# A change to a kernel

A Trainium2 kernel in raw Bass. Each change is traced through the code before it is run; then its result is given, and at the end why.

## The inputs

From the reference program:

~~~python
D_MODEL = 1024
BATCH = 1
SEQ = 256
DEPTH = 2
HEAD_DIM = 64
GROUP_HEADS = 4
GROUP_WIDTH = GROUP_HEADS * HEAD_DIM
N_GROUPS = 4
MIX_WIDTH = N_GROUPS * GROUP_WIDTH
ROPE_THETA = 10000.0
EPS = 1e-6
Q_BLOCK = 128
NEG = -1e30
MLA_Q_RANK = 192
MLA_KV_RANK = 128
MLA_NOPE = 64
MLA_ROPE = 32
MLA_V = 64
MLA_QK = MLA_NOPE + MLA_ROPE
SWA_KV_HEADS = 2
WINDOW = 128
MOBA_BLOCK = 256
MOBA_TOPK = 3
D_FF = 2816
CONV_WIDTH = 3
PLE_DIM = 256
SB_COLS = 3 * GROUP_WIDTH
MLA_COLS = MLA_Q_RANK + MLA_KV_RANK + MLA_ROPE
SWA_COLS = GROUP_WIDTH + 2 * SWA_KV_HEADS * HEAD_DIM
MOBA_COLS = 3 * GROUP_WIDTH
OFF_SB = 0
OFF_MLA = OFF_SB + SB_COLS
OFF_SWA = OFF_MLA + MLA_COLS
OFF_MOBA = OFF_SWA + SWA_COLS
N_IN = OFF_MOBA + MOBA_COLS
kernel_name = 'hybrid_parallel_head_groups_block'
_drawn_inputs = setup_inputs
def setup_inputs(seed: int = 0) -> dict:
    key = jax.random.key(seed)
    ks = jax.random.split(key, 32)
    f32 = jnp.float32
    def nrm(k, shape, fan_in):
        return jax.random.normal(k, shape, f32) * (fan_in ** -0.5)
    def gain(k, shape):
        return 1.0 + 0.05 * jax.random.normal(k, shape, f32)
    L = DEPTH
    return {
        'x': jax.random.normal(ks[0], (BATCH, SEQ, D_MODEL), f32),
        'p': jax.random.normal(ks[1], (DEPTH, BATCH, SEQ, PLE_DIM), f32),
        'positions': jnp.tile(jnp.arange(SEQ, dtype=jnp.int32)[None, :], (BATCH, 1)),
        'attn_norm': gain(ks[2], (L, D_MODEL)),
        'w_in': nrm(ks[3], (L, D_MODEL, N_IN), D_MODEL),
        'mla_q_norm': gain(ks[4], (L, MLA_Q_RANK)),
        'mla_w_uq': nrm(ks[5], (L, MLA_Q_RANK, GROUP_HEADS * MLA_QK), MLA_Q_RANK),
        'mla_kv_norm': gain(ks[6], (L, MLA_KV_RANK)),
        'mla_w_ukv': nrm(ks[7], (L, MLA_KV_RANK, GROUP_HEADS * (MLA_NOPE + MLA_V)), MLA_KV_RANK),
        'mla_q_gain': gain(ks[8], (L, MLA_QK)),
        'mla_k_gain': gain(ks[9], (L, MLA_QK)),
        'swa_q_gain': gain(ks[10], (L, HEAD_DIM)),
        'swa_k_gain': gain(ks[11], (L, HEAD_DIM)),
        'swa_sinks': 0.5 * jax.random.normal(ks[12], (L, GROUP_HEADS), f32),
        'moba_q_gain': gain(ks[13], (L, HEAD_DIM)),
        'moba_k_gain': gain(ks[14], (L, HEAD_DIM)),
        'group_norm': gain(ks[15], (L, MIX_WIDTH)),
        'w_o': nrm(ks[16], (L, MIX_WIDTH, D_MODEL), MIX_WIDTH * 2 * DEPTH),
        'ffn_norm': gain(ks[17], (L, D_MODEL)),
        'w_up': nrm(ks[18], (L, D_MODEL, 2 * D_FF), D_MODEL),
        'conv_w': nrm(ks[19], (L, CONV_WIDTH, 2 * D_FF), CONV_WIDTH),
        'conv_b': 0.01 * jax.random.normal(ks[20], (L, 2 * D_FF), f32),
        'w_down': nrm(ks[21], (L, D_FF, D_MODEL), D_FF * 2 * DEPTH),
        'ple_proj': nrm(ks[22], (L, PLE_DIM, D_MODEL), PLE_DIM * 2 * DEPTH),
        'ple_gate': nrm(ks[23], (L, D_MODEL, D_MODEL), D_MODEL),
    }
def setup_inputs(seed=0):
    import zlib
    import numpy as np
    out = dict(_drawn_inputs(seed))
    spreads = {}
    factors = {'mla_q_norm': 4.667,
     'mla_q_gain': 4.278,
     'mla_k_gain': 4.526,
     'swa_q_gain': 4.066,
     'swa_k_gain': 4.485,
     'swa_sinks': 64.0,
     'moba_q_gain': 4.8,
     'moba_k_gain': 4.567,
     'conv_b': 8.0}
    for name, (base, spread) in spreads.items():
        noise = np.random.default_rng([zlib.crc32(name.encode()), seed]).standard_normal(out[name].shape)
        drawn = base * np.exp(spread * noise) if base else spread * noise
        out[name] = __import__('jax').numpy.asarray(drawn.astype(out[name].dtype))
    for name, factor in factors.items():
        out[name] = (out[name] * factor).astype(out[name].dtype)
    return out
~~~

## The kernel

This version passes the check below. Parts that the changes do not touch are left out, as marked.

~~~python
from contextlib import ExitStack
import numpy as np
import concourse.bass as bass
from concourse import mybir
F32 = mybir.dt.float32
F32R = mybir.dt.float32r
BF16 = mybir.dt.bfloat16
I32 = mybir.dt.int32
ALU = mybir.AluOpType
ACT = mybir.ActivationFunctionType
AX = mybir.AxisListType
P = 128
D = 1024
SEQ = 256
DEPTH = 2
TT = SEQ // P
KT = D // P
# ... lines 18 to 21 left out
EPS = 1e-6
# ... lines 23 to 44 left out
DEEP = 6
# ... lines 46 to 74 left out
SLOT = 2048
UP_AT = 32
COLS = ([n * w for _, w, _, n in WIN_PARTS] + [n * D for _, n in WO_ROWS]
        + [SLOT] * (U_GATE - U_PROJ) + [n * D for _, n in GATE_ROWS])
# ... lines 79 to 83 left out
ST_X = _cols(8)
# ... lines 85 to 98 left out
PER_LAYER = {
    "x_squared": 8, "roots": 15, "mean_ready": 2, "up_first": 1, "hn_ready": 4, "xT_ready": 12, "hT_ready": 4, "roots_wide": 1, "row_root": 1,
    "xT_high": 12, "xT_low": 12, "pr_ready": 6, "squared": 7, "sums_ready": 4, "ssk_ready": 1,
    "lat_done": 2, "lat_T": 2, "cT_ready": 2, "mla_up": 2, "mla_up_ready": 4, "v_ready": 6,
    "mla_qk": 2, "mla_T": 2, "mT_ready": 4, "rrow_ready": 1, "up_high": 2, "up_low": 2, "cT_low": 2, "proj_high": 2, "proj_low": 2, "mla_high": 1, "mla_low": 1, "mla_a_high": 1, "mla_a_low": 1, "sbq_high": 1, "sbq_low": 1, "moba_qk": 1,
# ... lines 104 to 108 left out
    "wo_done": 3, "x_mid": 4, "low_copied": 2 * STEPS, "halves_summed": 2 * STEPS, "tap2": 4 * STEPS, "tap1": 4 * STEPS, "conv_done": 4 * STEPS,
# ... lines 110 to 121 left out
AT_START, AT_MIDDLE, AT_GATE = (4, 5, 6, 7), (0, 1, 2, 3), (4, 5, 6, 7)
PROJ_BANKS = (4, 6, 5, 7)
def part_heads(order, part):
    if part == 1:
# ... lines 126 to 132 stand in the diff
            return ctx.enter_context(nc.sbuf_tensor(name, shape, dt))
        def sem(name):
            return ctx.enter_context(nc.semaphore(name))
        with nc.sbuf_tensor("raw", [P, DEEP, SLOT], F32) as raw:
            pass
        wl = sb("wl", [P, DEEP, SLOT], F32R)
# ... lines 139 to 145 left out
        gcol = sb("gcol", [P, DEPTH, KT])
# ... lines 147 to 152 left out
        x = sb("x", [P, TT, D])
        with nc.sbuf_tensor("proj_h", [P, SLOT], F32R) as proj_h:
            pass
        hT = sb("hT", [P, KT, SEQ])
        hT_hl = sb("hT_hl", [P, KT * 2 * SEQ + UP_AT], F32R)
# ... lines 158 to 161 left out
        gT_h = sb("gT_h", [P, 2, 2, SEQ], F32R)
        gT_l = sb("gT_l", [P, 2, 2, SEQ], F32R)
        with nc.sbuf_tensor("g_late", [P, 2, STEPS - EARLY, 2, SEQ], F32R) as g_late:
            pass
        hn = sb("hn", [P, TT, D])
        lat = sb("lat", [P, 1280])
        with nc.sbuf_tensor("mT_r", [P, 2 * H * SEQ], F32R) as mT_r:
            pass
        mT = sb("mT", [P, 2, H, SEQ])
# ... lines 171 to 173 left out
        rot = sb("rot", [P, TT, 512])
        uq_h = sb("uq_h", [P, 2, H * QK], F32R)
        tmp = sb("tmp", [P, 1024])
        with nc.sbuf_tensor("pT_l", [P, 2, SEQ], F32R) as pT_l:
            pass
        pT = sb("pT", [P, 2, SEQ])
        pT_h = sb("pT_h", [P, 2, SEQ], F32R)
        ng = sb("ng", [P, 2 * D])
        with nc.sbuf_tensor("uq_l", [P, 2, H * QK], F32R) as uq_l:
            pass
        uq = sb("uq", [P, 2, H * QK])
        with nc.sbuf_tensor("ukv_l", [P, H * 2 * HD], F32R) as ukv_l:
# ... lines 186 to 188 left out
        qk_moba = sb("qk_moba", [P, H + 2, SEQ])
        qk_swa = sb("qk_swa", [P, H + 1, SEQ])
        qk_sb = sb("qk_sb", [P, H + 2, SEQ])
        pr = sb("pr", [P, 2, TT, 512])
        with nc.sbuf_tensor("pb_r", [P, 1536], F32R) as pb_r:
            pass
        pb = sb("pb", [P, 1536])
        with nc.sbuf_tensor("pt_r", [P, 1536], F32R) as pt_r:
# ... lines 197 to 200 left out
        rrow = sb("rrow", [P, SEQ])
        ident = sb("ident", [P, P])
        neg_ones = sb("neg_ones", [P, P])
# ... lines 204 to 207 left out
        pos_i = sb("pos_i", [P, TT], I32)
        pos_f = sb("pos_f", [P, TT])
        st = sb("st", [P, ST_ALL])
        ps = ctx.enter_context(nc.psum_tensor("ps", [P, 8, 512], F32))
        mk = hT[:].rearrange("p k n -> p (k n)")[:, 0:TT * H * QK].rearrange(
            "p (t h n) -> p t h n", t=TT, h=H)
        mq = lat[:, 0:768].rearrange("p (t h n) -> p t h n", t=TT, h=H)
# ... lines 215 to 217 left out
        oT = lat[:, 0:512]
        cT_h, cT_l = (a[:, 0:768].rearrange("p (k n) -> p k n", k=3) for a in (pb_r, pt_r))
# ... lines 220 to 224 left out
        hT_all, hU_all = (hT_hl[:, a:a + KT * 2 * SEQ].rearrange("p (k a n) -> p k a n", k=KT, a=2)
# ... lines 226 to 232 left out
        def mixed(high, g):
            return (gT_h if high else gT_l)[:, 0] if g == GROUP_ORDER[0] else (
                hT_h if high else hT_l)[:, 2 * g:2 * g + 2, :]
        cv = [pb[:, 0:1024].rearrange("p (a n) -> p a n", a=4),
# ... lines 237 to 248 stand in the diff
        consts_made = sem("consts_made")
        signs_made = sem("signs_made")
        rope_step, rope_arg, rope_sin = sem("rope_step"), sem("rope_arg"), sem("rope_sin")
        rope_done = sem("rope_done")
        dve_step, pool_step = sem("dve_step"), sem("pool_step")
        F = {name: sem(name) for name in PER_LAYER}
        block = ctx.enter_context(nc.Block())
        def load_small(eng, layer):
            eng.dma_start(sg[:, 0:S_ALL], small_gains[layer].partition_broadcast(P)
                          ).then_inc(F["sg_landed"], 16)
            eng.dma_start(uq[:, 0, :], w_uq[layer][0:P, :]).then_inc(F["uq_landed"], 16)
            for rows in (slice(0, QR - P), slice(QR - P, P)):
                eng.dma_start(uq[rows, 1, :], w_uq[layer][P:QR, :]).then_inc(F["uq2_landed"], 16)
            eng.dma_start(ukv[:], w_ukv[layer]).then_inc(F["ukv_landed"], 16)
        def before(layer):
            return {name: layer * count for name, count in PER_LAYER.items()}
        def quarter(i):
            t, half = divmod(i, 2)
            return t, slice(half * 512, (half + 1) * 512)
        def stat(a, n=1):
            return st[:, a:a + n]
        def per_head(ap, width):
            return ap.unsqueeze(2).broadcast_to([P, ap.shape[1], width])
# ... lines 272 to 274 left out
            n = len(WHOLE) + 1
            return layer * (UNITS - n) + (u + 1 - n if u >= U_FFN else HIGHS[u + 1])
        def lows(layer, u):
            return layer * LOWS[U_POOL] + LOWS[u + 1]
        def ffn_lows(layer, u):
# ... lines 280 to 287 stand in the diff
                    slot, k = u % DEEP, src.shape[1]
                    if layer or u >= DEEP:
                        sp.wait_ge(w_used, layer * UNITS + u - DEEP + 1 + RING)
                    sp.dma_start(raw[:, slot, 0:COLS[u]].rearrange("p (k n) -> p k n", k=k),
                                 src).then_inc(raw_landed[slot], 16)
                def rows(w, k, n):
                    return w[layer][k * P:(k + n) * P, :].rearrange("(k p) n -> p k n", p=P)
                def load_up(s, half):
                    w = w_up[layer].rearrange("(k p) n -> p k n", p=P)
                    c = s * 256 + half * DFF
# ... lines 298 to 307 stand in the diff
                        load_up(s, half)
                    if s == 2 and layer + 1 < DEPTH:
                        load_small(sp, layer + 1)
                for s in range(STEPS):
# ... lines 312 to 314 left out
            for i in range(4):
                t, c = quarter(i)
                sp.wait_ge(F["x_done"], 4 * (DEPTH - 1) + i + 1)
                sp.dma_start(out[0, t * P:(t + 1) * P, c], x[:, t, c]).then_inc(out_landed, 16)
            sp.wait_ge(out_landed, 16 * 4)
        @block.gpsimd
        def _(pool):
            for t, v in ((neg_half, -0.5), (ident, 0.0), (causal, 0.0), (above, 0.0),
                         (neg_tri, -1.0), (neg_ones, -1.0)):
# ... lines 324 to 342 left out
            def mean(a, n, width):
                return pool.tensor_scalar(stat(a, n), stat(a, n), 1.0 / width, EPS, ALU.mult,
                                          ALU.add)
            def inverse_root(a, n):
                return pool.tensor_tensor(stat(a + n, n), stat(a, n), neg_half[:, 0:n], ALU.pow)
            for layer in range(DEPTH):
                base = before(layer)
                def low(u, done=ffn_l_made):
                    slot, n = u % DEEP, COLS[u]
                    pool.wait_ge(h_made, highs(layer, u))
                    pool.tensor_tensor(wl[:, slot, 0:n], raw[:, slot, 0:n],
                                       w_high(u)[:, 0:n].bitcast(F32), ALU.subtract
                                       ).then_inc(done, 1)
# ... lines 356 to 361 stand in the diff
                                                   stat(ST_X + 2 * t + 1), ALU.add))
                        chained(mean(ST_X + 4 + t, 1, 1))
                    pool.tensor_tensor(stat(ST_X + 6 + t), stat(ST_X + 4 + t), neg_half[:, 0:1],
                                       ALU.pow).then_inc(F["roots"], 1)
# ... lines 366 to 369 left out
                def query_scale(rs, r, width):
                    pool.tensor_scalar(stat(rs, 8).rearrange("p (t h) -> p t h", t=TT), r,
                                       width ** -0.5, 0.0, ALU.mult, ALU.add
                                       ).then_inc(F["roots"], 1)
                def heads_root(a, kh, rs, n, group=None):
# ... lines 375 to 377 left out
                    sums, r = (stat(o, m).rearrange("p (t h) -> p t h", t=TT) for o in (a, a + m))
# ... lines 379 to 394 left out
                def make_tables():
                    for i, c in enumerate((S_SWAQ, S_SWAK, S_MOBAQ, S_MOBAK)):
                        def gain(a, n):
                            return sg[:, a:a + n].unsqueeze(1).broadcast_to([P, TT, n])
                        for o, table, g in (
# ... lines 400 to 402 left out
                            last = pool.tensor_tensor(o, table, g, ALU.mult)
# ... lines 404 to 413 left out
                ssk = stat(ST_M + 8, 8).rearrange("p (t h) -> p t h", t=TT)
                chained(pool.tensor_tensor(ssk, ssk, stat(ST_PE, 2).unsqueeze(2)
                                           .broadcast_to([P, TT, H]), ALU.add))
# ... lines 417 to 436 left out
        def _(act):
            act.dma_start(gcol[:], attn_cols).then_inc(gcol_landed, 16)
            def x_square(i):
                t, c = quarter(i)
                return act.activation(hn[:, t, c], x[:, t, c], ACT.Square, scale=D ** -0.5,
                                      accum_out=stat(ST_X + i))
            for layer in range(DEPTH):
# ... lines 444 to 458 left out
                def x_high(n, banks, quarters=range(4)):
                    for k in quarters:
                        t, half = divmod(k, 2)
                        c = slice(4 * half, 4 * half + 4), slice(t * P, (t + 1) * P)
                        if n == 0:
                            act.wait_ge(F["hT_ready"], base["hT_ready"] + k + 1)
                            src = hT[:, c[0], c[1]]
                        else:
                            act.wait_ge(F["xT_ready"], base["xT_ready"] + n + k + 1)
                            src = ps[:, banks[k], :].rearrange("p (k n) -> p k n", k=4)
                        act.activation((hU_h if n == 4 else hT_h)[:, c[0], c[1]], src, ACT.Copy
                                       ).then_inc(F["xT_high"], 1)
                def latent_high(a, unit, layer, name):
                    n = COLS[unit]
                    act.wait_ge(raw_landed[unit], (layer * (UNITS // DEEP) + 1) * 16)
                    act.activation(a[:, 0:n], raw[:, unit, 0:n], ACT.Copy).then_inc(F[name], 1)
                def copied(dst, src, ready, n, done, **kw):
# ... lines 476 to 479 left out
                    act.activation(dst, src, ACT.Copy, **kw).then_inc(F[done], 1)
                def rooted(dst, src, t, name, n, done):
# ... lines 482 to 485 left out
                    act.activation(dst, src, ACT.Identity, scale=stat(ST_X + 6 + t)
                                   ).then_inc(F[done], 1)
                def exps(g, rs, den, order=PAIRED, parts=range(PARTS)):
# ... lines 489 to 492 left out
                    for part in parts:
# ... lines 494 to 497 left out
                        for i, col in enumerate(cols):
                            c = PART_COLS[part].start + i * w
                            act.activation(pb[:, c:c + w],
                                           ps[:, PART_BANKS[part], i * w:(i + 1) * w], ACT.Exp,
                                           bias=stat(NB + col), scale=stat(rs + col),
                                           accum_out=stat(den + col)
# ... lines 504 to 508 left out
                def group_squares(n):
# ... lines 510 to 514 left out
                    for t in range(TT):
                        src = hn[:, t, c:c + GW] if n else ps[:, 3, t * GW:(t + 1) * GW]
                        act.activation(junk(t), src, ACT.Square,
                                       accum_out=stat(ST_G + 4 * n + t)
                                       ).then_inc(F["group_sq"], 1)
                def junk(t):
                    return lat[:, 768 + t * GW:768 + (t + 1) * GW]
# ... lines 522 to 524 left out
                           ps[:, 7, :].rearrange("p (k n) -> p k n", k=2),
                           "groups_T", n + 1, "mix_ready")
                if layer:
                    x_high(0, AT_START, (0, 1))
                    act.wait_ge(F["x_done"], 4 * layer)
# ... lines 530 to 541 stand in the diff
                    act.wait_ge(consts_made, 12)
                    for o, t in ((neg_tri_r, neg_tri), (neg_ones_r, neg_ones)):
                        act.activation(o[:], t[:], ACT.Copy).then_inc(signs_made, 1)
                if layer == 0:
                    act.wait_ge(rope_arg, 1)
                    for table, a in ((rope_s[:, :, 32:64], 0), (rope_c[:, :, 0:32], 64)):
                        act.activation(table, tmp[:, a:a + 64].rearrange("p (t n) -> p t n", t=TT),
                                       ACT.Sin).then_inc(rope_sin, 1)
                act.dma_start(pT[:], p_cols[layer]).then_inc(F["p_landed"], 16)
# ... lines 551 to 553 left out
                for t in range(TT):
                    rooted(pr[:, 0, t, 0:MLA_COLS], ps[:, t, 0:MLA_COLS], t, "unit", M_MLA_B,
                           "pr_ready")
                for t in range(TT):
                    act.wait_ge(F["pr_ready"], base["pr_ready"] + t + 1)
                    act.activation(rot[:, t, 0:MLA_COLS], pr[:, 0, t, 0:MLA_COLS], ACT.Square
# ... lines 560 to 571 left out
                act.dma_start(ng[:], norm_gains[layer, D:3 * D].partition_broadcast(P)
# ... lines 573 to 579 left out
                act.activation(rot[:, :, 0:H * QK], mq.rearrange("p t h n -> p t (h n)"),
                               ACT.Square).then_inc(F["squared"], 1)
                for t in range(TT):
                    act.activation(
                        tmp[:, t * 256:(t + 1) * 256].rearrange("p (h n) -> p h n", h=H),
                        mkv[:, t, :, 0:NOPE], ACT.Square).then_inc(F["squared"], 1)
# ... lines 586 to 593 left out
                for b in range(3):
                    c = slice(b * 512, (b + 1) * 512)
                    act.wait_ge(F["sb_abs"], base["sb_abs"] + b + 1)
                    act.activation(sb_e[:, c], sb_e[:, c], ACT.Exp, scale=-1.0
# ... lines 598 to 607 left out
                act.activation(rot[:], pr[:, 1], ACT.Square).then_inc(F["squared"], 1)
# ... lines 609 to 627 left out
                for t in range(TT):
                    rooted(pr[:, 1, t, 0:384], ps[:, SWA_BANKS[t], 0:384], t, "unit", M_SWA_B,
                           "pr_ready")
                    act.activation(v_swa[:, t, :], ps[:, SWA_BANKS[t], 384:512], ACT.Identity,
                                   scale=stat(ST_X + 6 + t)).then_inc(F["v_ready"], 1)
# ... lines 633 to 671 left out
                act.activation(stat(SNK, 8), stat(SNK, 8), ACT.Exp).then_inc(F["sink_exp"], 1)
# ... lines 673 to 681 left out
                for i in range(4):
                    act.wait_ge(F["x_mid"], base["x_mid"] + i + 1)
                    x_square(i).then_inc(F["x_squared"], 1)
# ... lines 685 to 696 left out
                def taps(s, half):
                    par, bank = s % 2, 4 * (1 - s % 2) + 2 * half
                    act.wait_ge(F["halves_summed"], base["halves_summed"] + 2 * s + half + 1)
                    for j in range(2):
                        f = s * 2 + half * FT + j
                        act.activation(cv[par][:, 2 * half + j, :], ps[:, bank + j, 0:SEQ],
                                       ACT.Identity, bias=conv[:, 3, f:f + 1],
                                       scale=conv[:, 2, f:f + 1]).then_inc(F["tap2"], 1)
# ... lines 705 to 737 left out
                for b in range(4):
# ... lines 739 to 745 left out
                    if layer + 1 < DEPTH and b:
                        act.wait_ge(F["x_done"], base["x_done"] + b)
                        x_square(b - 1).then_inc(F["x_squared"], 1)
        @block.tensor
        def _(pe):
            pe.sem_inc(w_used, RING)
# ... lines 752 to 756 left out
            for layer in range(DEPTH):
# ... lines 758 to 774 left out
                def project_tile(u, t, banks, col, quarters=None, part=None):
                    (slot, high), (_, w, k0, n) = unit(u), WIN_PARTS[u]
                    if quarters is not None:
                        pe.wait_ge(F["hT_ready"], base["hT_ready"] + 2 * t + quarters + 1)
                    for i in part or range(n):
                        k, c, tok = k0 + i, slice(i * w, (i + 1) * w), slice(t * P, (t + 1) * P)
                        o = ps[:, banks[t], col:col + w]
                        if u in WHOLE:
                            mm = pe.matmul(o, hT[:, k, tok], raw[:, slot, c], start=k == 0,
                                           stop=k == KT - 1, skip_group_check=True)
                        else:
                            mm = split_product(o, hT_h[:, k, tok], hT_l[:, k, tok],
                                               high[:, c], wl[:, slot, c], k == 0,
                                               k == KT - 1)
                    if t == TT - 1 and i == n - 1:
                        mm.then_inc(w_used, 1)
# ... lines 791 to 803 left out
                def x_T(src, banks, ready, quarters=range(4)):
                    for k in quarters:
                        t, half = divmod(k, 2)
                        if ready:
                            pe.wait_ge(F[ready[0]], base[ready[0]] + ready[1] + k + 1)
                        elif layer:
                            pe.wait_ge(F["x_done"], 4 * (layer - 1) + k + 1)
                        else:
                            pe.wait_ge(x_landed[t], 16)
                        for j in range(4):
                            c = (4 * half + j) * P
                            mm = pe.transpose(ps[:, banks[k], j * P:(j + 1) * P],
                                              src[:, t, c:c + P], ident[:])
                        mm.then_inc(F["xT_ready"], 1)
                def wide(u, n, k0, act_h, act_l, first, last, name=None):
                    slot, high = unit(u)
                    for b in range(4):
                        t, half = divmod(b, 2)
                        tok = slice(t * P, (t + 1) * P)
# ... lines 823 to 866 left out
                def half_scores(g, q, k, order):
# ... lines 868 to 871 left out
                    def tile_1(i):
                        h, j = order[i], i % 2
                        return pe.matmul(ps[:, 5 + i // 2, j * 256:(j + 1) * 256],
                                         q(h)[:, P:SEQ], k(h)[:, 0:SEQ], start=False, stop=True,
# ... lines 876 to 897 left out
                def pv(g, v, bank, order=PAIRED):
                    for part in range(PARTS):
# ... lines 900 to 910 left out
                        for k in range(TT):
                            for i in (part, part + 1):
                                c = PART_COLS[part].start + (i - part) * 256 + k * P
                                mm = pe.matmul(head_out(i, bank)[:, P:SEQ], v(order[i], k),
# ... lines 915 to 917 left out
                def o_turned(n, bank, order=PAIRED):
# ... lines 919 to 922 left out
                        for j in range(2):
                            mm = pe.transpose(o[:, :, j, :] if order == PAIRED else o[:, j],
                                              oT[:, j * 256 + t * P:j * 256 + (t + 1) * P],
                                              ident[:])
                    mm.then_inc(F["o_T"], 1)
                def latent_B(t, lows):
                    tok = slice(t * P, (t + 1) * P)
                    pe.wait_ge(F["mla_low"], base["mla_low"] + 1)
                    name = "xT_low" if lows else "xT_high"
                    pe.wait_ge(F[name], base[name] + 2 * t + 2)
                    for i in range(KT // 2):
                        k, c = KT // 2 + i, slice(i * MLA_COLS, (i + 1) * MLA_COLS)
                        o = ps[:, t, 0:MLA_COLS]
                        if lows:
                            mm = pe.matmul(o, hT_l[:, k, tok], pt_r[:, c], start=False,
                                           stop=k == KT - 1, skip_group_check=True)
                        else:
                            pe.matmul(o, hT_h[:, k, tok], pt_r[:, c], start=False, stop=False,
                                      skip_group_check=True)
                            pe.matmul(o, hT_h[:, k, tok], wl[:, M_MLA_B, c], start=False,
                                      stop=False, skip_group_check=True)
                    if lows and t == TT - 1:
                        mm.then_inc(w_used, 1)
                def latent_A(t, lows):
                    tok = slice(t * P, (t + 1) * P)
# ... lines 948 to 950 left out
                    for k in range(KT // 2):
                        o, c = ps[:, t, 0:MLA_COLS], slice(k * MLA_COLS, (k + 1) * MLA_COLS)
                        if lows:
                            mm = pe.matmul(o, hT_l[:, k, tok], pb_r[:, c], start=False,
                                           stop=False, skip_group_check=True)
                        else:
                            pe.matmul(o, hT_h[:, k, tok], pb_r[:, c], start=k == 0, stop=False,
                                      skip_group_check=True)
                            pe.matmul(o, hT_h[:, k, tok], mT_r[:, c], start=False, stop=False,
                                      skip_group_check=True)
# ... lines 961 to 972 stand in the diff
                    latent_B(0, False)
                    x_T(x, AT_START, None, quarters=(3,))
                    latent_B(0, True)
                    latent_A(1, False)
                    latent_B(1, False)
                    latent_A(1, True)
                    latent_B(1, True)
                pe.wait_ge(F["xT_low"], base["xT_low"] + 4)
                pe.wait_ge(F["sbq_low"], base["sbq_low"] + 1)
                project_T(M_SB_Q, 2, blocks=range(0, KT // 2), halves=True)
                project_T(M_SB_Q, 2, blocks=range(KT // 2, KT))
                pe.wait_ge(F["roots_wide"], base["roots_wide"] + 1)
                for t in range(TT):
                    mm = pe.transpose(ps[:, 7, 256 + t * P:256 + (t + 1) * P],
                                      tmp[:, 768 + t * P:768 + (t + 1) * P], ident[:])
                mm.then_inc(F["row_root"], 1)
                project_T(M_SB_K, 3, columns=(0,))
# ... lines 990 to 995 left out
                project_T(M_SB_K, 3, columns=(1,))
# ... lines 997 to 1001 left out
                for t in range(TT):
                    tok = slice(t * P, (t + 1) * P)
                    o = ps[:, 4 + 2 * t, 0:H * QK]
                    split_product(o, cT_h[:, 0, tok], cT_l[:, 0, tok], uq_h[:, 0, :],
                                  uq_l[:, 0, :], True, False)
                    pe.matmul(o, cT_h[:, 1, tok], uq_h[:, 1, :], start=False, stop=False,
                              skip_group_check=True)
                    pe.matmul(o, cT_h[:, 1, tok], uq_l[:, 1, :], start=False, stop=True,
                              skip_group_check=True)
                    split_product(ps[:, 5 + 2 * t, :], cT_h[:, 2, tok], cT_l[:, 2, tok],
# ... lines 1012 to 1097 left out
                def project_out(n, banks=range(4), blocks=None):
# ... lines 1099 to 1101 left out
                    for b in banks:
                        t, half = divmod(b, 2)
                        tok = slice(t * P, (t + 1) * P)
# ... lines 1105 to 1197 left out
                def project_p(n, blocks=range(2)):
                    slot, _ = unit(U_PROJ)
                    t, half = divmod(n, 2)
                    for k in blocks:
                        c = slice(k * D + half * 512, k * D + half * 512 + 512)
                        tok = slice(t * P, (t + 1) * P)
# ... lines 1204 to 1264 left out
                for t in range(TT):
                    tok = slice(t * P, (t + 1) * P)
# ... lines 1267 to 1284 left out
                def gate(n, t, half):
                    (k0, m), (slot, high), b = GATE_ROWS[n], unit(U_GATE + n), 2 * t + half
                    tok = slice(t * P, (t + 1) * P)
# ... lines 1288 to 1308 left out
        def _(dve):
            tt, stt, ts = dve.tensor_tensor, dve.scalar_tensor_tensor, dve.tensor_scalar
# ... lines 1311 to 1320 left out
            def rope_angles():
                dve.wait_ge(pos_landed, 16)
# ... lines 1323 to 1349 left out
            def turned(layer, k):
                base = before(layer)
                t, half = divmod(k, 2)
                dve.wait_ge(F["xT_ready"], base["xT_ready"] + k + 1)
                c = slice(4 * half, 4 * half + 4)
                tt(hT[:, c, t * P:(t + 1) * P],
                   ps[:, AT_START[k], :].rearrange("p (k n) -> p k n", k=4),
                   gcol[:, layer, c].unsqueeze(2).broadcast_to([P, 4, P]), ALU.mult
                   ).then_inc(F["hT_ready"], 1)
            for layer in range(DEPTH):
                base = before(layer)
                def x_mean(t):
                    dve.wait_ge(F["x_squared"], base["x_squared"] + 4 + 2 * t + 2)
                    stt(stat(ST_X + 4 + t), stat(ST_X + 2 * t), EPS, stat(ST_X + 2 * t + 1),
                        ALU.add, ALU.add).then_inc(F["mean_ready"], 1)
# ... lines 1365 to 1373 left out
                def x_low(n, banks, quarters=range(4)):
                    for k in quarters:
                        t, half = divmod(k, 2)
                        o = (slice(None), slice(4 * half, 4 * half + 4), slice(t * P, (t + 1) * P))
                        dve.wait_ge(F["xT_high"], base["xT_high"] + n + k + 1)
                        src = hT[o] if n == 0 else ps[:, banks[k], :].rearrange(
                            "p (k n) -> p k n", k=4)
                        h, l = (hU_h, hU_l) if n == 4 else (hT_h, hT_l)
                        tt(l[o], src, h[o].bitcast(F32), ALU.subtract
                           ).then_inc(F["xT_low"], 1)
                def latent_low(o, a, unit, n, high, low):
                    dve.wait_ge(F[high], n)
                    c = slice(0, COLS[unit])
                    tt(o[:, c], raw[:, unit, c], a[:, c].bitcast(F32), ALU.subtract
                       ).then_inc(F[low], 1)
# ... lines 1389 to 1400 left out
                def rotated(kh, name):
                    if kh == H:
                        tt(rot[:], rot[:], tmp2, ALU.add).then_inc(F[name], 1)
# ... lines 1404 to 1455 left out
                def keys_scaled(a, kh, root):
                    dve.wait_ge(F["roots"], base["roots"] + root)
                    m = TT * (H + kh)
                    r = stat(a + m, m).rearrange("p (t h) -> p t h", t=TT)
                    k = pr[:, 1, :, GW:GW + kh * HD].rearrange("p t (h n) -> p t h n", h=kh)
                    chained(tt(k, k, r[:, :, H:H + kh].unsqueeze(3).broadcast_to([P, TT, kh, HD]),
                               ALU.mult))
                def row_max(g, rs, order=PAIRED, sinks=None):
                    if g:
                        dve.wait_ge(F["probs_ready"], base["probs_ready"] + 8 * g)
                    for part in range(PARTS):
# ... lines 1467 to 1471 left out
                        chained(dve.tensor_reduce(
                            col(MX), ps[:, PART_BANKS[part], :].rearrange("p (h n) -> p h n", h=n),
                            AX.X, ALU.max))
                        if sinks is None:
                            stt(col(NB), col(MX), -1.0, col(rs), ALU.mult, ALU.mult
# ... lines 1477 to 1480 left out
                        chained(tt(col(MX), col(MX), col(rs), ALU.mult))
                        chained(tt(col(MX), col(MX), sink, ALU.max))
                        ts(col(NB), col(MX), -1.0, None, ALU.mult
# ... lines 1484 to 1495 left out
                def out_heads(n):
                    return group_cols(hn, n).rearrange("p t (h n) -> p t h n", h=H)
# ... lines 1498 to 1500 left out
                def divided(n, bank, den):
                    chained(dve.reciprocal(stat(RDEN, 8), stat(den, 8)))
                    dve.wait_ge(F["o_T"], base["o_T"] + n + 1)
                    tt(out_heads(n), ps[:, bank, :].rearrange("p (t h n) -> p t h n", t=TT, h=H),
                       stat(RDEN, 8).rearrange("p (t h) -> p t h", t=TT).unsqueeze(3)
                       .broadcast_to([P, TT, H, HD]), ALU.mult).then_inc(F["group_out"], 1)
                def group_norm(n):
                    dve.wait_ge(F["roots"], base["roots"] + (10 + n if n else 9))
                    c = GROUP_ORDER[n] * GW
                    for t in range(TT):
                        o, g = hn[:, t, c:c + GW], ng[:, G_GROUP + c:G_GROUP + c + GW]
                        src = o if n else ps[:, 3, t * GW:(t + 1) * GW]
                        last = stt(o, src, stat(ST_G + 4 * n + 2 + t), g, ALU.mult, ALU.mult)
# ... lines 1514 to 1523 stand in the diff
                        turned(layer, k)
                        x_low(0, AT_START, (k,))
                if layer == 0:
                    rope_angles()
                low(M_SB_Q, halves=True)
                dve.wait_ge(F["roots"], base["roots"] + 2)
                for t in range(TT):
                    last = ts(tmp[:, 768 + t * P:768 + (t + 1) * P], neg_ones[:],
                              stat(ST_X + 6 + t), -1.0, ALU.mult, ALU.mult)
# ... lines 1533 to 1538 left out
                for a, c, w in ((ST_L, 0, QR), (ST_L + 2, QR, KVR), (ST_PE, QR + KVR, PE_DIM)):
                    last = dve.tensor_reduce(stat(a, 2), rot[:, :, c:c + w], AX.X, ALU.add)
                sums_made(last, 1)
                def rope32(o, src, scratch, shape):
                    full, half = [*shape, PE_DIM], [*shape, 16]
                    def table(a, c, w):
                        a = a[:, :, c:c + w]
                        return a if len(shape) == 2 else a.unsqueeze(2).broadcast_to([*shape, w])
                    one, two = scratch
                    tt(one, src, table(rope_c32, 0, PE_DIM), ALU.mult)
                    at = [slice(None)] * (len(shape))
                    for a in range(2):
                        last = tt(two[(*at, slice(a * 16, a * 16 + 16))],
                                  src[(*at, slice(16 - a * 16, 32 - a * 16))],
                                  table(rope_s32, a * 16, 16), ALU.mult)
                    chained(last)
                    return tt(o, one, two, ALU.add)
                kp = tmp[:, 512:576].rearrange("p (t n) -> p t n", t=TT)
                chained(tt(kp, pr[:, 0, :, QR + KVR:MLA_COLS],
                           sg[:, S_MLAK + NOPE:S_MLAK + QK].unsqueeze(1)
                           .broadcast_to([P, TT, PE_DIM]), ALU.mult))
                chained(rope32(kpe[:], kp, [tmp[:, 576 + 64 * a:640 + 64 * a].rearrange(
                    "p (t n) -> p t n", t=TT) for a in range(2)], [P, TT]))
                dve.wait_ge(F["roots"], base["roots"] + 3)
                for t in range(TT):
                    for j, (c, w, g) in enumerate(((0, P, S_QN), (QR, KVR, S_KVN))):
                        v = pr[:, 0, t, c:c + w]
                        stt(v, v, stat(ST_L + 4 + 2 * j + t), sg[:, g:g + w], ALU.mult, ALU.mult)
                    o = pr[:, 0, t, LAT_TWICE:LAT_TWICE + P].rearrange("p (a n) -> p a n", a=2)
                    v, g = (a.unsqueeze(1).broadcast_to([P, 2, QR - P]) for a in (
                        pr[:, 0, t, P:QR], sg[:, S_QN + P:S_QN + QR]))
                    last = stt(o, v, stat(ST_L + 4 + t), g, ALU.mult, ALU.mult)
# ... lines 1571 to 1576 left out
                for t in range(TT):
                    dve.wait_ge(F["cT_ready"], base["cT_ready"] + t + 1)
                    tok = slice(t * P, (t + 1) * P)
# ... lines 1580 to 1584 left out
                def sb_rooted(rows, heads, bank, scale):
                    c = ps[rows, bank, :].rearrange("p (k n) -> p k n", k=2)
                    stt(qk_sb[rows, heads, :], c, scale,
                        rrow[rows].unsqueeze(1).broadcast_to([rows.stop - rows.start, 2, SEQ]),
                        ALU.mult, ALU.mult).then_inc(F["sbT_ready"], 1)
# ... lines 1590 to 1631 left out
                for b in range(3):
                    c = slice(b * 512, (b + 1) * 512)
                    dve.wait_ge(F["sp_high"], base["sp_high"] + b + 1)
                    tt(pt_r[:, c], sb_sp[:, c], sp_h[b].bitcast(F32), ALU.subtract
                       ).then_inc(F["sp_low"], 1)
                dve.wait_ge(F["squared"], base["squared"] + 6)
                head_sums(ST_B, H, rot, 3)
# ... lines 1639 to 1668 left out
                tt(wl[:, U_PROJ % DEEP, :], raw[:, U_PROJ % DEEP, :], proj_h[:].bitcast(F32),
# ... lines 1670 to 1673 left out
                chained(tt(stat(DENS[2], 8), stat(DENS[2], 8), stat(SNK, 8), ALU.add))
# ... lines 1675 to 1680 left out
                def add_to_x(name, unit, done, quarters=range(4)):
                    for b in quarters:
                        t, c = quarter(b)
                        if b < 3:
# ... lines 1685 to 1690 stand in the diff
                tt(pT_l[:], pT[:], pT_h[:].bitcast(F32), ALU.subtract).then_inc(F["proj_low"], 1)
                add_to_x("wo_done", U_PROJ - 1, "x_mid", (2,))
                x_mean(0)
                add_to_x("wo_done", U_PROJ - 1, "x_mid", (3,))
                norm(1)
                low_part(U_FFN, 1)
                x_low(4, AT_MIDDLE)
                low(U_FFN + 1)
                def summed(s, half):
                    bank = 4 * (1 - s % 2) + 2 * half
                    dve.wait_ge(F["low_copied"], base["low_copied"] + 2 * s + half + 1)
                    o = ps[:, bank:bank + 2, 0:SEQ]
                    tt(o, o, low_halves[half], ALU.add).then_inc(F["halves_summed"], 1)
                    dve.wait_ge(F["halves_summed"], base["halves_summed"] + 2 * s + half + 1)
                def taps(s, half):
                    par, bank = s % 2, 4 * (1 - s % 2) + 2 * half
                    for tap, name, before in ((1, "tap1", "tap2"), (0, "conv_done", "tap1")):
                        d = 2 - tap
                        for j in range(2):
                            i = 2 * half + j
                            f = s * 2 + half * FT + j
                            o = cv[par][:, i, d:SEQ]
                            dve.wait_ge(F[before], base[before] + s * 4 + i + 1)
                            stt(o, ps[:, bank + j, 0:SEQ - d], conv[:, tap, f:f + 1], o,
                                ALU.mult, ALU.add).then_inc(F[name], 1)
                def product(s):
# ... lines 1717 to 1719 left out
                    tt(g, g, cv[s % 2][:, 2:4, :], ALU.mult).then_inc(F["prod"], 1)
# ... lines 1721 to 1730 left out
                    summed(s, 1)
                    taps(s, 1)
                    product(s)
                product_low(STEPS - 1)
                add_to_x("down_done", U_GATE - 1, "x_mlp")
                x_low(8, AT_GATE)
                if layer + 1 < DEPTH:
                    latent_low(wl[:, M_MLA_B], pt_r, M_MLA_B, layer + 2, "mla_high", "mla_low")
                    latent_low(mT_r, pb_r, M_MLA_A, layer + 1, "mla_a_high", "mla_a_low")
                for b in range(4):
                    t, c = quarter(b)
                    dve.wait_ge(F["sigmoid"], base["sigmoid"] + b + 1)
                    tt(hn[:, t, c], pp[b], hn[:, t, c], ALU.mult
                       ).then_inc(F["ple_term"], 1)
                    dve.wait_ge(F["ple_term"], base["ple_term"] + b + 1)
                    tt(x[:, t, c], x[:, t, c], hn[:, t, c], ALU.add).then_inc(F["x_done"], 1)
                    if layer + 1 < DEPTH and b == 2:
                        turned(layer + 1, 0)
                        turned(layer + 1, 1)
def kernel(x, p, positions, attn_norm, w_in, mla_q_norm, mla_w_uq, mla_kv_norm, mla_w_ukv,
# ... lines 1751 to 1755 left out
    norm_gains = np.concatenate([a["attn_norm"], a["ffn_norm"], a["group_norm"]], axis=1)
    attn_cols = a["attn_norm"].reshape(DEPTH, KT, P).transpose(2, 0, 1)
    small = np.concatenate([a[n] for n in (
        "swa_q_gain", "swa_k_gain", "moba_q_gain", "moba_k_gain", "mla_q_gain", "mla_k_gain",
        "mla_q_norm", "mla_kv_norm", "swa_sinks")], axis=1)
    taps = a["conv_w"].reshape(DEPTH, 3, 2 * FT, P).transpose(0, 3, 1, 2)
# ... lines 1762 to 1768 stand in the diff
    arrays = {k: np.ascontiguousarray(v) for k, v in arrays.items()}
    nc = bacc.Bacc("TRN2", target_bir_lowering=False, num_devices=1,
                   dynamic_dma_scratch_size=1024)
    args = [nc.dram_tensor(k, v.shape, mybir.dt.from_np(v.dtype), kind="ExternalInput").ap()
            for k, v in arrays.items()]
    out = nc.dram_tensor("out", (1, SEQ, D), F32, kind="ExternalOutput").ap()
    build(nc, *args, out)
    r = run_bass_kernel_spmd(nc, [arrays], core_ids=[0])
    return r.results[0]["out"]
~~~

## The check

Each version is built for the chip and then run in the instruction-level simulator with its race detector on. The run must end, and the outputs must be finite and agree with the reference within bounds. A version can fail by a data race, a semaphore race, a deadlock, NaN or inf, wrong values, a read of memory that it has not written, or a refusal by the build. The simulator fills memory that was never written with NaN and refuses most reads of bytes that still belong to an earlier tile.

## Change 1, to the kernel above

~~~diff
--- before.py
+++ after.py
@@ -126,7 +126,7 @@
         return slice(0, H)
     heads = order[part:part + 2]
     return slice(H + heads[0], H + heads[1] + 1, heads[1] - heads[0])
-def build(nc, x_in, p_cols, positions, w_in, w_uq, w_ukv, attn_cols, norm_gains,
+def build(nc, x_in, x_cols, p_cols, positions, w_in, w_uq, w_ukv, attn_cols, norm_gains,
           small_gains, w_o, w_up, conv_cols, w_down, ple_proj, ple_gate, out):
     with ExitStack() as ctx:
         def sb(name, shape, dt=F32):
@@ -237,12 +237,17 @@
               pt[:, 0:1024].rearrange("p (a n) -> p a n", a=4)]
         low_halves = [a[:, H:H + 2, :] for a in (qk_sb, qk_moba)]
         tmp2 = tmp[:].rearrange("p (t n) -> p t n", t=TT)
+        xT = hn[:].rearrange("p t n -> p (t n)").rearrange("p (k n) -> p k n", k=KT)
+        col_squares = [rot[:].rearrange("p t n -> p (t n)"), lat[:, 0:1024]]
+        col_sums = [tmp[:, 256 + half * SEQ:256 + (half + 1) * SEQ] for half in range(2)]
         raw_landed = [sem(f"raw_landed{n}") for n in range(DEEP)]
         h_made = sem("h_made")
         l_made = sem("l_made")
         ffn_l_made = sem("ffn_l_made")
         w_used = sem("w_used")
         x_landed = [sem(f"x_landed{t}") for t in range(TT)]
+        cols_landed = [sem(f"cols_landed{half}") for half in range(2)]
+        cols_summed, cols_added, cols_mean = sem("cols_summed"), sem("cols_added"), sem("cols_mean")
         pos_landed = sem("pos_landed")
         gcol_landed = sem("gcol_landed")
         out_landed = sem("out_landed")
@@ -280,8 +285,10 @@
             return layer * (UNITS - U_POOL) + (u + 1 - U_POOL)
         @block.sync
         def _(sp):
-            for t in range(TT):
-                sp.dma_start(x[:, t, :], x_in[0, t * P:(t + 1) * P, :]).then_inc(x_landed[t], 16)
+            def load_columns(half):
+                c = slice(4 * half, 4 * half + 4)
+                sp.dma_start(xT[:, c, :], x_cols[:, c, :]).then_inc(cols_landed[half], 16)
+            load_columns(0)
             for layer in range(DEPTH):
                 base = before(layer)
                 def load(src, u):
@@ -298,10 +305,16 @@
                     load(w[:, :, c:c + 256], unit_up(s, half))
                 for u, (c, w, k, n) in enumerate(WIN_PARTS):
                     load(rows(w_in, k, n)[:, :, c:c + w], u)
+                    if layer == 0 and u == M_MLA_A:
+                        load_columns(1)
                     if layer == 0 and u == M_SB_K:
                         load_small(sp, 0)
                 for n, (k, m) in enumerate(WO_ROWS):
                     load(rows(w_o, k, m), U_WO + n)
+                if layer == 0:
+                    for t in range(TT):
+                        sp.dma_start(x[:, t, :], x_in[0, t * P:(t + 1) * P, :]
+                                     ).then_inc(x_landed[t], 16)
                 load(rows(ple_proj, 0, 2), U_PROJ)
                 for s in range(STEPS):
                     for half in range(2):
@@ -356,6 +369,8 @@
                 def x_root(n, t):
                     if n:
                         pool.wait_ge(F["mean_ready"], base["mean_ready"] + t + 1)
+                    elif layer == 0:
+                        pool.wait_ge(cols_mean, 1)
                     else:
                         pool.wait_ge(F["x_squared"], base["x_squared"] + 2 * t + 2)
                         chained(pool.tensor_tensor(stat(ST_X + 4 + t), stat(ST_X + 2 * t),
@@ -530,12 +545,15 @@
                     x_square(3).then_inc(F["x_squared"], 1)
                     x_high(0, AT_START, (2, 3))
                 else:
-                    for t in range(TT):
-                        act.wait_ge(x_landed[t], 16)
-                        for half in range(2):
-                            x_square(2 * t + half).then_inc(F["x_squared"], 1)
-                    act.dma_start(pos_i[:], positions).then_inc(pos_landed, 16)
-                    x_high(0, AT_START)
+                    for half in range(2):
+                        act.wait_ge(cols_landed[half], 16)
+                        act.activation(col_squares[half].rearrange("p (k n) -> p k n", k=4),
+                                       xT[:, 4 * half:4 * half + 4, :], ACT.Square,
+                                       scale=D ** -0.5).then_inc(F["x_squared"], 2)
+                        if half == 0:
+                            act.dma_start(pos_i[:], positions).then_inc(pos_landed, 16)
+                            x_high(0, AT_START, (0,))
+                    x_high(0, AT_START, (1, 2, 3))
                     latent_high(pt_r, M_MLA_B, 0, "mla_high")
                 high(M_SB_Q, halves="sbq_high")
                 if layer == 0:
@@ -961,12 +979,19 @@
                     if lows:
                         mm.then_inc(w_used, 1)
                 if layer == 0:
-                    x_T(x, AT_START, None)
+                    pe.sem_inc(F["xT_ready"], 4)
                     project_tile(M_MLA_A, 0, (0, 1), 0, quarters=0)
                     project_tile(M_MLA_A, 1, (0, 1), 0, quarters=0)
+                    pe.wait_ge(cols_summed, 2)
                     for t in range(TT):
-                        latent_B(t, False)
-                        latent_B(t, True)
+                        for half in range(2):
+                            mm = pe.matmul(ps[:, 7, t:t + 1], col_sums[half][:, t * P:(t + 1) * P],
+                                           neg_ones[:, 0:1], start=half == 0, stop=half == 1,
+                                           skip_group_check=True)
+                    mm.then_inc(cols_added, 1)
+                    project_tile(M_MLA_B, 0, (0, 1), 0, quarters=1)
+                    latent_B(1, False)
+                    latent_B(1, True)
                 else:
                     x_T(x, AT_START, None, quarters=(2,))
                     project_tile(M_MLA_A, 0, (0, 1), 0, quarters=0)
@@ -1514,10 +1539,29 @@
                     last.then_inc(F["group_done"], 1)
                 if layer == 0:
                     dve.wait_ge(gcol_landed, 16)
-                    for k in range(4):
-                        turned(layer, k)
-                    x_low(0, AT_START)
+                    def columns(k):
+                        t, half = divmod(k, 2)
+                        dve.wait_ge(cols_landed[half], 16)
+                        c, tok = slice(4 * half, 4 * half + 4), slice(t * P, (t + 1) * P)
+                        tt(hT[:, c, tok], xT[:, c, tok],
+                           gcol[:, layer, c].unsqueeze(2).broadcast_to([P, 4, P]), ALU.mult
+                           ).then_inc(F["hT_ready"], 1)
+                    def column_sums(half):
+                        dve.wait_ge(F["x_squared"], 2 * half + 2)
+                        dve.tensor_reduce(
+                            col_sums[half], col_squares[half].rearrange("p (k n) -> p n k", k=4),
+                            AX.X, ALU.add).then_inc(cols_summed, 1)
+                    columns(0)
+                    column_sums(0)
+                    for k in range(1, 4):
+                        columns(k)
+                    column_sums(1)
+                    x_low(0, AT_START, (0,))
+                    dve.wait_ge(cols_added, 1)
+                    ts(stat(ST_X + 4, TT), ps[:, 7, 0:TT], -1.0, EPS, ALU.mult, ALU.add
+                       ).then_inc(cols_mean, 1)
                     latent_low(wl[:, M_MLA_B], pt_r, M_MLA_B, 1, "mla_high", "mla_low")
+                    x_low(0, AT_START, (1, 2, 3))
                 else:
                     x_low(0, AT_START, (0, 1))
                     for k in range(2, 4):
@@ -1685,6 +1729,8 @@
                             dve.wait_ge(F[name], base[name] + b + 1)
                         else:
                             unit_done(dve, layer, unit)
+                        if layer == 0 and done == "x_mid":
+                            dve.wait_ge(x_landed[t], 16)
                         tt(x[:, t, c], x[:, t, c], ps[:, b, :], ALU.add).then_inc(F[done], 1)
                 low_part(U_FFN, 0)
                 add_to_x("wo_done", U_PROJ - 1, "x_mid", (0, 1))
@@ -1762,7 +1808,8 @@
     bias = a["conv_b"].reshape(DEPTH, 1, 2 * FT, P).transpose(0, 3, 1, 2)
     conv_cols = np.concatenate([taps, bias], axis=2)
     p_cols = a["p"][:, 0].transpose(0, 2, 1).reshape(DEPTH, PLE // P, P, SEQ).transpose(0, 2, 1, 3)
-    arrays = {"x_in": a["x"], "p_cols": p_cols, "positions": a["positions"].reshape(TT, P).T, "w_in": a["w_in"],
+    x_cols = a["x"][0].T.reshape(KT, P, SEQ).transpose(1, 0, 2)
+    arrays = {"x_in": a["x"], "x_cols": x_cols, "p_cols": p_cols, "positions": a["positions"].reshape(TT, P).T, "w_in": a["w_in"],
               "w_uq": a["mla_w_uq"], "w_ukv": a["mla_w_ukv"], "attn_cols": attn_cols, "norm_gains": norm_gains,
               "small_gains": small, "w_o": a["w_o"], "w_up": a["w_up"], "conv_cols": conv_cols,
               "w_down": a["w_down"], "ple_proj": a["ple_proj"], "ple_gate": a["ple_gate"]}
~~~

### Trace

**Step 1. Inventory, in the diff's order.**
- `build` takes a new DRAM argument `x_cols`.
- New views: `xT` over `hn`; `col_squares` over `rot` and `lat[:, 0:1024]`; `col_sums` over `tmp[:, 256:512]` and `tmp[:, 512:768]`. New semaphores: `cols_landed[2]`, `cols_summed`, `cols_added`, `cols_mean`.
- Sync: `load_columns(0)` replaces the first `x` loads, `load_columns(1)` follows unit `M_MLA_A`, and the `x` loads move after `WO_ROWS`.
- Pool: in layer 0, `x_root(0, t)` waits for `cols_mean` instead of summing.
- ACT: two squares of `xT`, each adding 2 to `x_squared`; `x_high` is split.
- PE: `sem_inc(F["xT_ready"], 4)` replaces the transposes; four matmuls go into bank 7; `project_tile(M_MLA_B, 0, ...)` replaces `latent_B(0, ...)`.
- DVE: `columns`, `column_sums` and a `ts` out of bank 7; `x_low` is split around `latent_low`.
- DVE `add_to_x`: waits for `x_landed[t]`.
- Host: `x_cols` is built.

**Step 2. Does `x_cols` have the layout that `xT` expects?** `a["x"][0].T` is [1024, 256]. The reshape gives [8, 128, 256], and the transpose gives [128, 8, 256] with feature `k*128+p`. `xT` is `hn` flattened to 2048 and split as 8 x 256. Half 0 carries k 0..3 and half 1 carries k 4..7, on separate semaphores that each reach 16. The layout agrees with `hT[:, k, tok]`.

**Step 3. Is the mean still right?** ACT writes (x * D^-0.5)^2 to `col_squares[half]`, with 4 x 256 elements in 1024. `column_sums(0)` waits for `x_squared` 2 and `column_sums(1)` for 4; one engine adds 2 and 2. The reduce over k gives [P, 256]. The matmul uses `col_sums[half][:, t*P:(t+1)*P]` as lhsT and a -1 column as rhs, so output row = token holds minus the sum over partitions. Then `ts(..., -1.0, EPS, mult, add)` gives mean + EPS. Pool raises `ST_X+4+t` to -0.5 after `cols_mean` 1. The root has the same meaning as before.

**Step 4. Do the two groups in bank 7 clear each other?** For t=0, `start` is on half 0, then half 1 accumulates. For t=1, `start` clears the bits of the whole bank but not the data, as the Trainium skill's PSUM page states. Column 0 is already complete, so its value stays. The later transposes into `ps[:, 7, 256...]` wait for `roots_wide`; the DVE work for it follows `roots` 2, which follows `cols_mean`, so the `ts` read is over.

**Step 5. Does `neg_ones` exist before the matmul?** Pool writes it in the constants loop. PE's startup waits lie in lines 752 to 756, which are left out. That point cannot be settled from the printed lines.

**Step 6. Semaphore totals.** `x_squared` still gains 4 at the start of layer 0, so `x_mean`, with `base + 4 + 2*t + 2`, is unaffected. `xT_ready` still gains 4. In layer 0, `x_high(0, ...)` waits for `hT_ready`, raised by `columns` in the order k = 0, 1, 2, 3. The wait of `project_tile(M_MLA_A, 1, quarters=0)` is 2*1+0+1 = 3, and that of `project_tile(M_MLA_B, 0, quarters=1)` is 0+1+1 = 2. Both name the right block.

**Step 7. Can DVE and PE lock each other?** DVE waits for `cols_added` after `columns(0..3)`, both sums and `x_low` of quarter 0. PE raises `cols_added` after the `M_MLA_A` tiles (`hT_ready` 1 and 3) and `cols_summed` 2, all produced earlier in DVE's order. `x_low(0)` needs `xT_high` 1, which ACT makes after `hT_ready` 1. No cycle appears in the printed lines.

**Step 8. What does the new `project_tile(M_MLA_B, 0, (0, 1), 0, quarters=1)` read, and who changes it?** For a unit in `WHOLE` it runs
`pe.matmul(o, hT[:, k, tok], raw[:, slot, c], ...)`
for k = 4..7, with slot `M_MLA_B` and c from 0 to 4*352 = 1408. The bytes must still be the original fp32 weights.

`raw` is opened and closed by `with nc.sbuf_tensor("raw", ...) as raw: pass`, and `wl = sb("wl", [P, DEEP, SLOT], F32R)` follows with the same size. They therefore occupy the same bytes, which `low` also relies on when it turns `raw` into `wl` in place.

DVE runs `latent_low(wl[:, M_MLA_B], pt_r, M_MLA_B, 1, "mla_high", "mla_low")`, which is
`tt(o[:, c], raw[:, unit, c], a[:, c].bitcast(F32), ALU.subtract)`.
It overwrites slot `M_MLA_B`, columns 0..1407, with the low halves: the exact bytes that PE reads.

**Step 9. Does anything put the PE read before that write?** DVE order is: `cols_added` wait, `ts`, `latent_low`'s wait `dve.wait_ge(F["mla_high"], 1)`, then the write. `cols_added` is raised by the last bank 7 matmul, which precedes `project_tile(M_MLA_B, ...)` in PE's program, so it says nothing of the four reads. `mla_high` comes from ACT's `latent_high`, which waits for `raw_landed` and, through `x_high`, for `hT_ready`; none of these is raised by PE. The t=0 tile raises nothing either, since `w_used` is added only for `t == TT - 1`. PE's own wait is `hT_ready` 2 plus whatever `unit` waits for; a wait on PE could not hold DVE back.

So the read and the in-place write are unordered. The overview page of the Trainium skill says that engines run in parallel and are ordered only by semaphores. In the old order PE read this slot in `latent_B` only after `mla_low`, from `wl`, so the overwrite was harmless.

**Step 10. Does the finding depend on `M_MLA_B` being in `WHOLE`, whose definition is left out?** In the other branch PE reads `hT_h[:, k, tok]` and `hT_l[:, k, tok]` for k 4..7, tile 0. The visible wait is only `hT_ready` 2, which precedes ACT's `x_high` quarter 1 and DVE's `x_low` quarter 1, the latter placed after `latent_low`. The printed `project_tile` does not wait for `xT_high` or `xT_low`, so that branch would also read unordered data unless the unseen `unit` waits for them. The `hT_ready` wait suits the whole fp32 branch, as `M_MLA_A` is used.

**Step 11. Remaining places.** `latent_B(1, ...)` waits for `mla_low` and for `xT_high` / `xT_low` 4, so tile 1 is covered; its `start=False` adds to `M_MLA_A`'s sum in bank 1. `x` is now first read by `add_to_x` for `x_mid`, guarded by `x_landed[t]`. `rope_angles` writes `tmp` after DVE has seen `cols_added`, so PE has finished with `col_sums`.

**Step 12. Weighing.** The unordered pair on slot `M_MLA_B` exists on every schedule: PE's fp32 weight reads for tile 0 against DVE's in-place subtract. The race detector should report it early in layer 0. If the write overtook the reads, the values would also be wrong, but the race is met first. The unseen wait for `neg_ones` is a lesser doubt and would be a race as well. The forecast is a data race.

Verdict before the run: it fails with a data race (chance of passing: 6 in 100).

### Result

The version read memory that it had not written, or went out of bounds.

~~~text
RuntimeError: Attempt to read data for sbuf tensor raw (id: 6) accessed memory that's potentially conflicting with
  - wl (line 133, 
~~~

## Trying a fix

Step 9 found this fault. The message, cut after "wl (line 133,", refuses a read of `raw` (id 6) whose bytes `wl` holds: PE's `M_MLA_B` tile 0 after `latent_low`. `cols_added` must follow that tile; moving the tile ahead of the bank 7 matmuls needs no new semaphore.

~~~diff
--- before.py
+++ after.py
@@ -983,4 +983,5 @@
                     project_tile(M_MLA_A, 0, (0, 1), 0, quarters=0)
                     project_tile(M_MLA_A, 1, (0, 1), 0, quarters=0)
+                    project_tile(M_MLA_B, 0, (0, 1), 0, quarters=1)
                     pe.wait_ge(cols_summed, 2)
                     for t in range(TT):
@@ -990,5 +991,4 @@
                                            skip_group_check=True)
                     mm.then_inc(cols_added, 1)
-                    project_tile(M_MLA_B, 0, (0, 1), 0, quarters=1)
                     latent_B(1, False)
                     latent_B(1, True)
~~~

Matmuls complete in program order, so `cols_added` 1 now also covers the tile's reads, and DVE waits for it before `latent_low`. The tile needs `hT_ready` 2, which `columns(1)` gives before DVE's wait, so no cycle shows and no count changes. Left are the unseen waits in `unit` and step 5's doubt about `neg_ones`; the patch is more likely than not to pass. Chance of passing: 77 in 100.

The patched version passed the check.

The run confirms that holding the DVE write back until tile 0 is read removes the refusal; the patched version was not run on a chip. It cures the fault by moving the tile ahead of the bank 7 matmuls. That gives up some freedom: `cols_added`, and so the mean, now also waits for the tile. A separate semaphore raised after the tile and awaited just before `latent_low` would avoid that, so `cols_added` itself need not follow the tile; that form was not run. The wait in `unit` stays unprinted.

## Why change 1 failed

The deciding rule is the check's: most reads through one tensor are refused where the bytes still belong to another, here `wl` after the write by `latent_low`.

A chip could be harmed too: the overview page of the Trainium skill calls unsynchronised access to the same memory a real hazard, and a late PE read would multiply by low halves. Not run on a chip.

In the kernel before change 1, PE read the slot as `wl`, after `mla_low`.

The trace in hindsight. Steps 8 and 9 reached the cause; step 12 forecast the wrong kind of failure: "the race is met first". It weighed the race only against wrong values and left out the check on ownership of bytes. Step 8 had already written down that `raw` and `wl` are two tensors on the same bytes, and the statement of the check says that the simulator "refuses most reads of bytes that still belong to an earlier tile". Together with `pe.matmul(o, hT[:, k, tok], raw[:, slot, c], ...)` after a write through `wl`, that pointed to a refused read.

The printed lines do not settle the order in time: `cols_added` was raised after the bank 7 matmuls, so PE could go on to its reads while DVE still had the `ts` and the wait for `mla_high`. An overwrite before the last of the reads was possible, not certain.

Step 5's doubt about `neg_ones` is untouched by the repair: the patched version keeps those matmuls, adds no wait for `neg_ones` and passes.

To carry over. When a change makes one engine read staged weights under their original name, look for a later in-place conversion of that slot under an aliasing name, and for a wait that holds it back until the reads end. If the names differ, the checker may refuse the read before it reports any race.
